# A change to a kernel

A Trainium2 kernel in raw Bass. Each change is traced through the code before it is run; then its result is given, and at the end why.

## The inputs

From the reference program:

~~~python
D_MODEL = 1024
BATCH = 1
SEQ = 256
DEPTH = 2
CONV_WIDTH = D_MODEL // 2
CONV_GROUPS = 8
CONV_K = 3
HEAD_DIM = 64
ATT_WIDTH = D_MODEL - CONV_WIDTH
ATT_HEADS = ATT_WIDTH // HEAD_DIM
IN_WIDTH = 3 * CONV_WIDTH + 3 * ATT_WIDTH
MOBA_BLOCK = 256
MOBA_TOPK = 3
QUERY_CHUNK = 32
ROPE_THETA = 10000.0
N_GROUPS = 4
EXPERTS_PER_GROUP = 4
N_EXPERTS = N_GROUPS * EXPERTS_PER_GROUP
TOP_K_IN_GROUP = 2
D_FF_EXPERT = D_MODEL // 4
EPS = 1e-6
NEG = -1e30
kernel_name = "hymba_conv_moba_hmoe_adaln"
_drawn_inputs = setup_inputs
def setup_inputs(seed: int = 0) -> dict:
    key = jax.random.key(seed)
    ks = jax.random.split(key, 24)
    f32 = jnp.float32
    D, L = D_MODEL, DEPTH
    def nrm(k, shape, s):
        return jax.random.normal(k, shape, f32) * s
    x = jax.random.normal(ks[0], (BATCH, SEQ, D), f32)
    c = jax.random.normal(ks[1], (BATCH, D), f32)
    offset = jax.random.randint(ks[2], (BATCH, 1), 0, 4096, dtype=jnp.int32)
    positions = offset + jnp.arange(SEQ, dtype=jnp.int32)[None, :]
    return {
        "x": x,
        "c": c,
        "positions": positions,
        "norm1_g": 1.0 + nrm(ks[3], (L, D), 0.02),
        "norm2_g": 1.0 + nrm(ks[4], (L, D), 0.02),
        "w_ada": nrm(ks[5], (L, D, 6 * D), 0.5 * D ** -0.5),
        "b_ada": nrm(ks[6], (L, 6 * D), 0.02),
        "w_in": nrm(ks[7], (L, D, IN_WIDTH), D ** -0.5),
        "conv_w": nrm(ks[8], (L, CONV_K, CONV_WIDTH), CONV_K ** -0.5),
        "q_norm_g": 1.0 + nrm(ks[9], (L, HEAD_DIM), 0.02),
        "k_norm_g": 1.0 + nrm(ks[10], (L, HEAD_DIM), 0.02),
        "conv_out_g": 1.0 + nrm(ks[11], (L, CONV_WIDTH), 0.02),
        "attn_out_g": 1.0 + nrm(ks[12], (L, ATT_WIDTH), 0.02),
        "w_out": nrm(ks[13], (L, D, D), D ** -0.5),
        "w_router_group": nrm(ks[14], (L, D, N_GROUPS), D ** -0.5),
        "b_router_group": nrm(ks[15], (L, N_GROUPS), 0.01),
        "w_router_expert": nrm(ks[16], (L, D, N_EXPERTS), D ** -0.5),
        "b_router_expert": nrm(ks[17], (L, N_EXPERTS), 0.01),
        "w_gate": nrm(ks[18], (L, N_EXPERTS, D, D_FF_EXPERT), D ** -0.5),
        "w_up": nrm(ks[19], (L, N_EXPERTS, D, D_FF_EXPERT), D ** -0.5),
        "w_down": nrm(ks[20], (L, N_EXPERTS, D_FF_EXPERT, D), D_FF_EXPERT ** -0.5),
    }
def setup_inputs(seed=0):
    import zlib
    import numpy as np
    out = dict(_drawn_inputs(seed))
    spreads = {}
    factors = {'norm1_g': 4.453,
     'norm2_g': 4.272,
     'q_norm_g': 8.0,
     'k_norm_g': 8.0,
     'conv_out_g': 6.026,
     'attn_out_g': 6.671,
     'b_router_group': 6.695,
     'b_router_expert': 8.0}
    for name, (base, spread) in spreads.items():
        noise = np.random.default_rng([zlib.crc32(name.encode()), seed]).standard_normal(out[name].shape)
        drawn = base * np.exp(spread * noise) if base else spread * noise
        out[name] = __import__('jax').numpy.asarray(drawn.astype(out[name].dtype))
    for name, factor in factors.items():
        out[name] = (out[name] * factor).astype(out[name].dtype)
    return out
~~~

## The kernel

This version passes the check below. Parts that the changes do not touch are left out, as marked.

~~~python
from contextlib import ExitStack
import concourse.bass as bass
import numpy as np
from concourse import mybir
ALU = mybir.AluOpType
ACT = mybir.ActivationFunctionType
AX = mybir.AxisListType
F32 = mybir.dt.float32
F32R = mybir.dt.float32r
I32 = mybir.dt.int32
P = 128
EPS = 1e-6
# ... lines 13 to 20 left out
RING = 6
RAW = 10
SUM_FROM = 4
SLOTS = 64
PAIR_BANK = (0, 2, 0, 2)
PASSES = ((0, 0), (0, 1), (1, 0))
def trunk(nc, x, c, positions, norm1_g, norm2_g, w_ada, b_ada, w_in, conv_w, q_norm_g, k_norm_g,
          conv_out_g, attn_out_g, w_out, w_rg, b_rg, w_re, b_re, w_gate, w_up, w_down, out):
    _, S, D = x.shape
    L = norm1_g.shape[0]
    CW = conv_out_g.shape[1]
    AW = attn_out_g.shape[1]
    HD = q_norm_g.shape[1]
    H = AW // HD
    NE, _, F = w_gate.shape[1:]
# ... lines 36 to 38 left out
    T = S // P
    KD = D // P
# ... lines 41 to 46 left out
    HALVES = 32
# ... lines 48 to 56 left out
    with ExitStack() as ctx:
        def sb(name, shape, dt=F32):
            return ctx.enter_context(nc.sbuf_tensor(name, shape, dt))
        def sem(name):
            return ctx.enter_context(nc.semaphore(name))
        ps = ctx.enter_context(nc.psum_tensor("ps", [P, 8, 512], F32))
        raw = sb("raw", [P, RAW, 2048])
        whi = sb("whi", [P, RING, 1024], F32R)
        wlo = sb("wlo", [P, RING, 1024], F32R)
        mod_rows = sb("mod_rows", [P, 512])
        gates = sb("gates", [P, 2, D])
        res = sb("res", [P, T, D])
        act_hi = sb("act_hi", [P, KD, S], F32R)
        act_lo = sb("act_lo", [P, KD, S], F32R)
# ... lines 71 to 78 left out
        hf = wflat[:, 0:KD * S].rearrange("p (k s) -> p k s", k=KD)
# ... lines 80 to 84 left out
        rowsel2 = sb("rowsel2", [P, 2])
# ... lines 86 to 90 left out
        mod_col = sb("mod_col", [P, 2, KD, 8 * L])
# ... lines 92 to 101 left out
        mod_t = sb("mod_t", [P, 2, 2, KD])
        stat = sb("stat", [P, 64])
        before = sb("before", [P, P])
# ... lines 105 to 123 left out
        xn_hi = act_hi[:, :, :].rearrange("p k s -> p (k s)").rearrange("p (t d) -> p t d", t=T)
        xn_lo = act_lo[:, :, :].rearrange("p k s -> p (k s)").rearrange("p (t d) -> p t d", t=T)
        hg = (qkT[:, :, :, :].rearrange("p w c s -> p (w c) s"),
              cbc[:, :, :, :].rearrange("p a c s -> p (a c) s"))
        sel = whi[:, 0:2, :]
        selT = wlo[:, 0:2, :].rearrange("p a (b s) -> p (a b) s", s=P)
        y_pair = (whi[:, 2, :], wlo[:, 2, :])
        y_spare = (whi[:, 5, :], wlo[:, 5, :])
# ... lines 132 to 157 left out
        hi_done = sem("hi_done")
        lo_done = sem("lo_done")
        unit_used = sem("unit_used")
# ... lines 161 to 166 left out
        mod_sum = sem("mod_sum")
        mod_read = sem("mod_read")
        mod_ready = sem("mod_ready")
# ... lines 170 to 172 left out
        rstd_ready = sem("rstd_ready")
        xn_ready = [sem(f"xn_ready{t}") for t in range(T)]
        xn_upper = sem("xn_upper")
        xT_done = sem("xT_done")
# ... lines 177 to 184 stand in the diff
        proj_evac = sem("proj_evac")
        qk_sum = sem("qk_sum")
        qk_root = sem("qk_root")
        rope_done = sem("rope_done")
# ... lines 189 to 257 left out
        for l in range(L):
            chunks += [("G", l), ("M", l), ("A", l + 1)] if l + 1 < L else [("G1", l), ("M", l), ("G2", l)]
        chunk_of = {q: i for i, q in enumerate(chunks)}
        steps_before = [sum(1 for kind, _ in chunks[:i] if kind[0] != "G") for i in range(len(chunks))]
        gates_before = [sum(1 for kind, _ in chunks[:i] if kind[0] == "G") for i in range(len(chunks))]
        chunk_units = [4 if kind in ("A0", "A1", "G1", "G2") else KD for kind, _ in chunks]
        pe_steps = [SUM_FROM + 1 if kind == "M" else n for (kind, _), n in zip(chunks, chunk_units)]
# ... lines 265 to 269 left out
        def slot(n):
            return (n + 1) % RING
        stream = [("a", 0, k) for k in range(4)] + [("w", 0, 0), ("w", 0, 1)]
        stream += [("a", 1, 0), ("a", 1, 1), ("w", 0, 2), ("a", 1, 2), ("a", 1, 3)]
        for l in range(L):
            stream += [("w", l, u) for u in range(3 if l == 0 else 2, 11)]
            g, late = chunk_of[("G" if l + 1 < L else "G1", l)], chunk_of[("A", l + 1) if l + 1 < L else ("G2", l)]
            stream += [("a", g, k) for k in range(chunk_units[g])]
            stream += [("w", l, u) for u in range(11, 14)]
            stream += [("a", chunk_of[("M", l)], k) for k in range(0, 4)]
            stream.append(("w", l, 14))
            stream += [("a", chunk_of[("M", l)], k) for k in range(4, KD)]
# ... lines 282 to 296 left out
        for unit in stream:
            if unit[0] == "x":
                continue
# ... lines 300 to 307 left out
        def _(sp):
            def load(unit):
# ... lines 310 to 312 left out
                if kind == "a":
                    which, layer = chunks[l]
                    row = ada_v[layer, :, i, :]
                    if which in ("A0", "A1"):
                        c0 = 512 * int(which == "A1")
                        for j in range(2):
                            sp.dma_start(dst.rearrange("p (j v n) -> p j v n", j=2, v=2)[:, j, :, :],
                                         ada_v[layer, :, 2 * i + j, 0:2 * D].rearrange("p (v n) -> p v n", v=2)
                                         [:, :, c0:c0 + 512]).then_inc(raw_full[r], 16)
                        return
                    if which in ("G1", "G2"):
                        c0 = (2 if which == "G1" else 5) * D
# ... lines 325 to 332 left out
                elif kind == "w" and i < 12:
                    blk, half = in_unit(i)
                    step = 2 if unit == ("w", 0, 0) else 4
                    for k0 in range(0, 4, step):
                        sp.dma_start(dst.rearrange("p (k n) -> p k n", k=4)[:, k0:k0 + step, :],
                                     win_v[l, :, 4 * half + k0:4 * half + k0 + step, blk * 512:(blk + 1) * 512]
                                     ).then_inc(w_rest if k0 else raw_full[r], 16)
                elif kind == "w":
                    s, half = (i - 12) // 2, i % 2
                    sp.dma_start(dst.rearrange("p (k n) -> p k n", k=2),
                                 wout_v[l, s, :, 2 * half:2 * half + 2, :]).then_inc(raw_full[r], 16)
# ... lines 344 to 351 left out
            def wait_free(unit):
# ... lines 353 to 357 left out
                elif kind == "w":
                    sp.wait_ge(lo_done, HALVES * l + 2 * i + 2)
# ... lines 360 to 390 left out
            for t in range(T):
                for n in range(2):
                    cols = slice(n * 512, (n + 1) * 512)
# ... lines 394 to 397 left out
        def _(pool):
# ... lines 399 to 429 left out
            pool.wait_ge(mod_ready, 2)
# ... lines 431 to 442 left out
            for l in range(L - 1):
                pool.wait_ge(mod_sum, steps_before[chunk_of[("G", l)]])
                for g in range(2):
                    c0 = (3 * g + 2) * D
                    pool.dma_start(mod_rows[64 * g:64 * g + 33:32, :],
                                   b_ada[l, c0:c0 + D].rearrange("(h n) -> h n", h=2)).then_inc(gate_bias, 16)
                pool.wait_ge(gate_row_ready, l + 1)
                pool.dma_start(gate_line[l], mod_rows[0:97:32, :]).then_inc(gate_out, 16)
# ... lines 451 to 456 left out
            for g, kind in enumerate(("G1", "G2")):
                pool.wait_ge(mod_sum, steps_before[chunk_of[(kind, L - 1)]])
                c0 = (3 * g + 2) * D
                pool.dma_start(mod_rows[0:97:32, 0:256],
                               b_ada[L - 1, c0:c0 + D].rearrange("(h n) -> h n", h=4)).then_inc(gate_bias, 16)
                pool.wait_ge(gate_row_ready, L + g)
                line = gate_line[L - 1, 2 * g:2 * g + 2].rearrange("r n -> (r n)")
                pool.dma_start(line.rearrange("(h n) -> h n", h=4), mod_rows[0:97:32, 0:256]).then_inc(gate_out, 16)
# ... lines 465 to 469 left out
        def _(act):
            steps = [0]
            def link(ins):
                steps[0] += 1
                ins.then_inc(act_step, 1)
                act.wait_ge(act_step, steps[0])
# ... lines 476 to 484 left out
            def split_half(l, i):
                n = HALVES * l + i
# ... lines 487 to 491 left out
                if n >= RING:
                    act.wait_ge(unit_used, n - RING + 1)
                if l > 0 and i < RING and slot(n) < 3:
                    act.wait_ge(scatter_done, (NP + 1) * l)
                elif l > 0 and i == 2:
                    act.wait_ge(scatter_done, (NP + 1) * l - 2)
                act.activation(whi[:, slot(n), :], raw[:, r, (i % 2) * 1024:(i % 2 + 1) * 1024], ACT.Copy
                               ).then_inc(hi_done, 1)
# ... lines 500 to 502 left out
            def ada_out(kind, l):
                q = chunk_of[(kind, l)]
                act.wait_ge(ada_used, units_before[q + 1])
                if q > 0:
                    act.wait_ge(mod_sum, steps_before[q])
                if kind == "M":
                    act.wait_ge(gate_full, 16 * (l + 1))
                act.activation(mod_rows[:, :], ps[:, 6, :], ACT.Copy).then_inc(mod_evac, 1)
            def root(m, t):
                act.wait_ge(rstd_sum, T * m + t + 1)
# ... lines 513 to 526 stand in the diff
            eps_col = stat[:, 63:64]
            act.wait_ge(crep_ready, 1)
            link(act.activation(stat[:, 40:40 + KD], c_col[:, :], ACT.Silu))
            act.activation(c_rep[:, :, :], stat[:, 40:40 + KD].unsqueeze(2).to_broadcast([P, KD, 32]),
                           ACT.Copy).then_inc(crep_ready, 1)
# ... lines 532 to 540 left out
            for bank in (2, 3):
                act.wait_ge(xT_done, bank + 1)
                ins = act.activation(hf[:, 2 * bank:2 * bank + 2, :],
# ... lines 544 to 547 left out
            for bank in (2, 3):
                split_half(0, 4 + bank)
                act.wait_ge(mod_ready, 2)
                act.wait_ge(hf_raw, 1)
                for j in (2 * bank, 2 * bank + 1):
                    ins = act.activation(hf[:, j, :], hf[:, j, :], ACT.Identity, scale=mod_t[:, 0, 1, j:j + 1],
                                         bias=mod_t[:, 0, 0, j:j + 1])
                ins.then_inc(hf_act, 1)
            for l in range(L):
                n0 = HALVES * l
# ... lines 558 to 568 left out
                def qk_out(w):
                    act.wait_ge(unit_used, n0 + 8 + 2 * w)
# ... lines 571 to 575 left out
                def exps(u):
                    act.wait_ge(max_ready, 4 * l + u + 1)
                    for h in (2 * u, 2 * u + 1):
                        for t in range(T):
                            cols = slice(0, P) if t == 0 else slice(P, 384)
# ... lines 581 to 598 left out
                act.wait_ge(unit_used, n0 + 12)
# ... lines 600 to 603 left out
                act.wait_ge(unit_used, n0 + 16)
# ... lines 605 to 629 left out
                act.wait_ge(unit_used, n0 + 24)
# ... lines 631 to 640 left out
                for j in range(KC):
                    ins = act.activation(hf[:, KC + j, :], ps[:, 4 + j // 2, (j % 2) * S:(j % 2 + 1) * S],
# ... lines 643 to 645 left out
                ada_out("M", l)
# ... lines 647 to 665 left out
                act.wait_ge(mod_ready, m + 2)
                for pair, bank in ((1, 5), (3, 1)):
# ... lines 668 to 672 left out
                    ins.then_inc(hf_act, 1)
# ... lines 674 to 700 left out
                def y_high(p):
                    for n in range(2):
# ... lines 703 to 705 left out
                        cols = slice(n * 512, (n + 1) * 512)
# ... lines 707 to 737 left out
                with act.If(act.value_load(over_i[0:1, l:l + 1], min_val=0, max_val=1) > 0):
                    act.wait_ge(x_in, l + 1)
                    for k in range(KD):
                        ins = act.activation(hfx[:, k, :], ps[:, k // 2, (k % 2) * S:(k % 2 + 1) * S],
                                             ACT.Identity, scale=mod_t[:, 1, 1, k:k + 1],
                                             bias=mod_t[:, 1, 0, k:k + 1])
# ... lines 744 to 755 left out
        def _(dve):
            steps = [0]
            def link(ins):
                steps[0] += 1
                ins.then_inc(dve_step, 1)
                dve.wait_ge(dve_step, steps[0])
# ... lines 762 to 766 left out
            def split_half(l, i):
                n = HALVES * l + i
                dve.wait_ge(hi_done, n + 1)
                dve.tensor_tensor(wlo[:, slot(n), :],
                                  raw[:, ring_slot[("w", l, i // 2)], (i % 2) * 1024:(i % 2 + 1) * 1024],
                                  whi[:, slot(n), :].bitcast(F32), ALU.subtract).then_inc(lo_done, 1)
# ... lines 773 to 775 left out
            def square_sum(t, cols, out):
                return dve.tensor_tensor_reduce(out=tokmaj[:, t, cols], in0=res[:, t, cols], in1=res[:, t, cols],
                                                scale=1.0, scalar=0.0, op0=ALU.mult, op1=ALU.add,
# ... lines 779 to 788 left out
            dve.memset(rowsel2[:, :], 0.0)
            link(dve.memset(rowsel[:, :], 0.0))
            for i in range(4):
                dve.memset(rowsel2[32 * i:32 * i + 1, i % 2:i % 2 + 1], 1.0)
# ... lines 793 to 800 left out
            link(dve.tensor_scalar(ang[:, 1, :, :], ang[:, 0, :, :], 1.0 / (2 * np.pi), TOP_MAGIC,
                                   ALU.mult, ALU.add))
            link(dve.tensor_scalar(ang[:, 2, :, :], ang[:, 1, :, :], -TOP_MAGIC, None, ALU.add))
            for part in (TWO_PI_A, TWO_PI_B, TWO_PI_C):
                link(dve.scalar_tensor_tensor(out=ang[:, 0, :, :], in0=ang[:, 2, :, :], scalar=-float(part),
                                              in1=ang[:, 0, :, :], op0=ALU.mult, op1=ALU.add))
            link(dve.tensor_scalar(ang[:, 1, :, :], ang[:, 0, :, :], float(np.pi / 2), None, ALU.add))
            link(dve.tensor_scalar(ang[:, 2, :, :], ang[:, 1, :, :], float(np.pi), None, ALU.is_gt))
            link(dve.scalar_tensor_tensor(out=ang[:, 1, :, :], in0=ang[:, 2, :, :], scalar=-float(2 * np.pi),
                                          in1=ang[:, 1, :, :], op0=ALU.mult, op1=ALU.add))
# ... lines 811 to 814 left out
            for t in range(T):
                square_sum(t, slice(0, D), stat[:, t:t + 1]).then_inc(rstd_sum, 1)
            dve.wait_ge(const_ready, 5)
            dve.tensor_copy(slots[:, :], slots_i)
            dve.tensor_tensor(r_sum[:, :], ident[:, 0:NR], ident[:, 32:32 + NR], ALU.add).then_inc(rsum_ready, 1)
            for i in (2, 3):
                dve.wait_ge(rsum_ready, i - 1)
                dve.tensor_tensor(r_sum[:, :], r_sum[:, :], ident[:, 32 * i:32 * i + NR], ALU.add
                                  ).then_inc(rsum_ready, 1)
            for t in range(T):
                token_scale(0, t)
            dve.wait_ge(lines_T, 1)
            dve.tensor_copy(mod_col[:, :, :, :],
# ... lines 828 to 842 stand in the diff
                dve.wait_ge(mod_sum, step + 1)
                dve.tensor_tensor(mod_t[:, h, :, :].rearrange("p v (a j) -> p v a j", a=2),
# ... lines 845 to 851 stand in the diff
            def gate_row(kind, l):
                q = chunk_of[(kind, l)]
                width = 512 if kind == "G" else 256
                dve.wait_ge(ada_used, units_before[q + 1])
                dve.wait_ge(gate_bias, 32 * (L - 1) + 16 * (gates_before[q] - L + 2) if kind != "G" else 32 * (l + 1))
                dve.tensor_tensor(mod_rows[:, 0:width], ps[:, 6, 0:width], mod_rows[:, 0:width], ALU.add
# ... lines 858 to 880 stand in the diff
            for l in range(L):
                n0 = HALVES * l
                if l > 0:
                    for t in range(T):
# ... lines 885 to 891 stand in the diff
                    dve.wait_ge(gqk_in, 32)
                    dve.wait_ge(crep_ready, 4)
                for w in range(2):
                    for s in range(2):
                        for half in range(2):
                            hs = slice(half * HH, half * HH + HH)
# ... lines 898 to 903 left out
                def head_squares(w):
                    dve.wait_ge(proj_evac, 5 * l + 1 + w)
                    cols = slice(w * AW, (w + 1) * AW)
# ... lines 907 to 909 left out
                    dve.tensor_reduce(stat[:, 4:36].rearrange("p (t w h) -> p w t h", t=T, w=2)[:, w, :, :],
                                      squares.rearrange("p (t h d) -> p t h d", t=T, d=HD),
                                      AX.X, ALU.add).then_inc(qk_sum, 1)
# ... lines 913 to 918 left out
                for t in range(T):
# ... lines 920 to 932 left out
                    dve.tensor_tensor(q4[:, :, 0, :], xc[:, :, 0, :], xs[:, :, 1, :], ALU.subtract)
                    ins = dve.tensor_tensor(q4[:, :, 1, :], xc[:, :, 1, :], xs[:, :, 0, :], ALU.add)
# ... lines 935 to 938 left out
                def softmax_max(u):
# ... lines 940 to 942 left out
                    link(dve.scalar_tensor_tensor(out=rows, in0=ps[:, b0:b0 + 2, 0:384], scalar=SCALE,
                                                  in1=mask[:, :].unsqueeze(1).to_broadcast([P, 2, 384]),
                                                  op0=ALU.mult, op1=ALU.add))
                    for t in range(T):
                        cols = slice(0, P) if t == 0 else slice(P, 384)
# ... lines 948 to 962 left out
                dve.wait_ge(unit_used, n0 + 20)
# ... lines 964 to 970 left out
                for j in range(KC):
                    taps = [mix_col[:, j, 2 * L + 3 * l + k:2 * L + 3 * l + k + 1] for k in range(3)]
                    link(dve.tensor_scalar(cc[:, j, :], cg[:, j, 0:S], taps[0], None, ALU.mult))
                    for k in (1, 2):
                        link(dve.scalar_tensor_tensor(out=cc[:, j, :], in0=cg[:, j, k:k + S], scalar=taps[k],
                                                      in1=cc[:, j, :], op0=ALU.mult, op1=ALU.add))
# ... lines 977 to 979 left out
                dve.tensor_tensor(cb[:, 0:2, :], cb[:, 0:2, :], cb[:, 2:4, :], ALU.add).then_inc(csq_added, 1)
# ... lines 981 to 991 left out
                link(dve.tensor_copy(act_hi[:, 0:KC, :], cc))
                dve.tensor_tensor(act_lo[:, 0:KC, :], cc, act_hi[:, 0:KC, :].bitcast(F32),
                                  ALU.subtract).then_inc(ymc_ready, 1)
# ... lines 995 to 997 left out
                for t in range(T):
                    ins = dve.tensor_tensor_reduce(out=tokmaj[:, t, AW:2 * AW], in0=tokmaj[:, t, 0:AW],
                                                   in1=tokmaj[:, t, 0:AW], scale=1.0, scalar=0.0,
                                                   op0=ALU.mult, op1=ALU.add, accum_out=stat[:, t:t + 1])
# ... lines 1002 to 1009 left out
                def add_units(ks):
                    for k in ks:
                        unit = ("a", chunk_of[("M", l)], k)
# ... lines 1013 to 1025 left out
                dve.tensor_tensor(act_lo[:, KC:KD, :], hf[:, KC:KD, :], act_hi[:, KC:KD, :].bitcast(F32),
                                  ALU.subtract).then_inc(yma_ready, 1)
# ... lines 1028 to 1044 left out
                dve.wait_ge(unit_used, n0 + 32)
# ... lines 1046 to 1049 left out
                dve.tensor_tensor(stat[:, 1:2], stat[:, 60:61], stat[:, 61:62], ALU.add).then_inc(rstd_sum, 1)
# ... lines 1051 to 1056 left out
                dve.wait_ge(mod_ready, m + 2)
# ... lines 1058 to 1064 left out
                for t in range(T):
                    dve.wait_ge(xhi_ready, T * l + t + 1)
                    dve.tensor_tensor(xn_lo[:, t, :], tokmaj[:, t, :], xn_hi[:, t, :].bitcast(F32),
                                      ALU.subtract).then_inc(xlo_ready, 1)
# ... lines 1069 to 1114 left out
                dve.tensor_tensor(stat[:, 36:38], col(54), col(52), ALU.subtract).then_inc(rexp_in, 1)
# ... lines 1116 to 1131 left out
                link(dve.tensor_tensor(combine[:, :, :], oh1[:, :, :], oh2[:, :, :], ALU.add))
                pairs = combine[:, :, :].rearrange("p t (e i) -> p t e i", i=2)
                link(dve.tensor_copy(comb_parts[:, :, :, 0, :], pairs))
                dve.tensor_tensor(comb_parts[:, :, :, 1, :], pairs, comb_parts[:, :, :, 0, :].bitcast(F32),
                                  ALU.subtract).then_inc(comb_ready, 1)
                dve.wait_ge(cw_done, l + 1)
                for i in range(2):
                    rows = slice(SLOTS * i, SLOTS * (i + 1))
                    parts = ps[rows, 2, 0:4 * NP].rearrange("p (e a i) -> p e a i", a=2, i=2)
                    ins = dve.tensor_reduce(cw[rows, :], parts[:, :, :, i], AX.X, ALU.add)
                link(ins)
                def y_parts(p):
                    if l + 1 == L and p == 0:
                        dve.wait_ge(gate_full, 16 * (L + 1))
                    for n in range(2):
# ... lines 1147 to 1149 left out
                        cols = slice(n * 512, (n + 1) * 512)
                        dve.tensor_tensor(y_f[:, cols], ps[:, 2 + n, :], gates[:, 1, cols], ALU.mult
                                          ).then_inc(yg_ready, 1)
                    for n in range(2):
                        dve.wait_ge(yhi_ready, 2 * (NP * l + p) + n + 1)
                        cols = slice(n * 512, (n + 1) * 512)
                        y_hi, y_lo = y_spare if p == NP - 2 else y_pair
                        dve.tensor_tensor(y_lo[:, cols], y_f[:, cols], y_hi[:, cols].bitcast(F32), ALU.subtract
# ... lines 1158 to 1174 left out
                def moe_row(t):
                    dve.wait_ge(scatter_done, (NP + 1) * l + (NP + t if l + 1 < L else NP + 1 + 2 * t))
                    row = res[:, t, :].rearrange("p (a b) -> p a b", a=2)
                    return dve.tensor_tensor(row, row, ps[:, 4 + 2 * t:6 + 2 * t, :], ALU.add)
                def last_half_row(t, n):
                    dve.wait_ge(scatter_done, (NP + 1) * l + NP + 2 * t + n)
                    row = res[:, t, n * 512:(n + 1) * 512]
                    return dve.tensor_tensor(row, row, ps[:, 4 + 2 * t + n, :], ALU.add)
                dve.wait_ge(over_known, l + 1)
                with dve.If(dve.value_load(over_i[0:1, l:l + 1], min_val=0, max_val=1) > 0):
# ... lines 1185 to 1197 left out
                    for t in range(T):
                        x_link(dve.tensor_tensor(y_f.rearrange("p (a b) -> p a b", a=2), ps[:, 4 + 2 * t:6 + 2 * t, :],
                                                 gates[:, 1, :].rearrange("p (a b) -> p a b", a=2), ALU.mult))
                        dve.tensor_tensor(res[:, t, :], res[:, t, :], y_f, ALU.add).then_inc(x_added, 1)
# ... lines 1202 to 1218 left out
        def _(pe):
            def ada_acc(kind, l, ks):
                q = chunk_of[(kind, l)]
                if ks[0] == 0 and q > 0:
                    pe.wait_ge(mod_evac, steps_before[q])
                    if gates_before[q]:
                        pe.wait_ge(gate_row_ready, gates_before[q])
                for k in ks:
                    unit = ("a", q, k)
                    pe.wait_ge(raw_full[ring_slot[unit]], landed[unit])
                    if kind in ("G1", "G2"):
                        for j in range(2):
                            for i in range(4):
                                c0 = j * D + 256 * i
                                ins = pe.matmul(ps[32 * i:32 * i + 32, 6, 0:256], c_rep[:, 2 * k + j, :],
                                                raw[:, ring_slot[unit], c0:c0 + 256],
# ... lines 1235 to 1237 left out
                        continue
                    for i in range(4):
                        row = 2 * k + i // 2 if q < 2 else k
                        ins = pe.matmul(ps[32 * i:32 * i + 32, 6, :], c_rep[:, row, :],
                                        raw[:, ring_slot[unit], i * 512:(i + 1) * 512],
                                        start=(k == 0), stop=(kind != "M" and k == chunk_units[q] - 1),
# ... lines 1244 to 1247 left out
                for i in range(4):
                    ins = pe.matmul(ps[32 * i:32 * i + 32, 6, :], ones[:, 0:32], acc[:, i * 512:(i + 1) * 512],
                                    start=False, stop=True, skip_group_check=True)
                ins.then_inc(ada_used, 1)
# ... lines 1252 to 1267 stand in the diff
                ins.then_inc(mod_sum, 1)
            def spin(bank, n):
                for _ in range(n):
                    pe.matmul(ps[:, bank, 0:P], ident[:, :], ones[:, :], start=True, stop=True)
# ... lines 1272 to 1279 left out
                            ins = pe.transpose(ps[:, bank, (j % 2) * S + t * P:(j % 2) * S + (t + 1) * P],
                                               tokmaj[:, t, j * P:(j + 1) * P], ident[:, :])
                        if t == T - 1:
                            ins.then_inc(xT_done, 1)
# ... lines 1284 to 1290 stand in the diff
                        if m % 2 and t == T - 1 and pair == 2:
                            pe.wait_ge(xn_upper, m // 2 + 1)
                        for j in (2 * pair, 2 * pair + 1):
                            ins = pe.transpose(ps[:, bank, (j % 2) * S + t * P:(j % 2) * S + (t + 1) * P],
# ... lines 1295 to 1297 left out
            acts = (act_hi, act_lo)
            def wait_half(l, i):
                n = HALVES * l + i
                pe.wait_ge(lo_done, n + 1)
                return whi[:, slot(n), :], wlo[:, slot(n), :]
            pe.wait_ge(const_ready, 2)
            spin(5, 20)
# ... lines 1305 to 1308 left out
            for h in range(2):
                for k in range(KD):
                    rows = mod_lines[:, k * P:(k + 1) * P] if h == 0 else mod_lines[:, (k // 4) * 512 + k % 4:
                                                                                  (k // 4 + 1) * 512:4]
                    c0 = 8 * L * (KD * h + k)
                    pe.transpose(ps[:, 4, c0:c0 + 8 * L], rows, ident[0:8 * L, 0:8 * L])
            for j in range(KC):
                c0 = 16 * L * KD + 5 * L * j
                ins = pe.transpose(ps[:, 4, c0:c0 + 5 * L], mix_rows[:, j * P:(j + 1) * P],
                                   ident[0:5 * L, 0:5 * L])
            ins.then_inc(lines_T, 1)
            ada_acc("A0", 0, range(1, 3))
            first_transposes((0, 1))
# ... lines 1322 to 1341 stand in the diff
                            for j in range(KC):
                                for p, (pa, pw) in enumerate(PASSES):
                                    ins = pe.matmul(ps[:, bank + j // 2, (j % 2) * S:(j % 2 + 1) * S],
                                                    w[pw][:, kk * 512 + j * P:kk * 512 + (j + 1) * P],
                                                    acts[pa][:, k, :], start=(k == 0 and p == 0 and j % 2 == 0),
                                                    stop=(k == KD - 1 and p == 2), skip_group_check=True)
                        else:
                            for t in range(T):
                                for p, (pa, pw) in enumerate(PASSES):
                                    ins = pe.matmul(ps[:, bank + t, :], acts[pa][:, k, t * P:(t + 1) * P],
                                                    w[pw][:, kk * 512:(kk + 1) * 512],
                                                    start=(k == 0 and p == 0), stop=(k == KD - 1 and p == 2))
                    ins.then_inc(unit_used, 1)
                for u in range(6):
                    i, part = u % 3, u // 3
                    if l == 0 and i == 2 and part == 0:
                        pe.wait_ge(hf_raw, 1)
# ... lines 1359 to 1365 stand in the diff
                        in_half(2 * u + half, (4, 0, 2)[i], 4 * part + 2 * half, i == 2)
                        if l == 0 and u == 2 and half == 0:
                            first_cols(1)
                    if l == 0 and u == 1:
# ... lines 1370 to 1383 left out
                def scores(u):
                    for h, bank, _ in heads(u):
                        rows = slice((h % 2) * HD, (h % 2) * HD + HD)
                        for t in range(T):
                            cols = slice(0, P) if t == 0 else slice(P, 384)
# ... lines 1389 to 1398 left out
                def values(a):
                    for h in range(4 * a, 4 * a + 4):
                        p = work[:, h // 4, h % 4, :]
                        vs = slice(h * HD, (h + 1) * HD)
                        c0 = 2 * HD * (h % 4)
                        y0, y1 = slice(c0, c0 + HD), slice(c0 + HD, c0 + 2 * HD)
# ... lines 1405 to 1409 left out
                for half in range(4):
                    in_half(12 + half, 4, 2 * half, True)
                gate_kind = "G" if l + 1 < L else "G1"
                half_units = chunk_units[chunk_of[(gate_kind, l)]] // 2
# ... lines 1414 to 1422 left out
                for half in range(3):
                    in_half(16 + half, 4, 2 * half, True)
# ... lines 1425 to 1432 left out
                for half in range(3):
                    in_half(20 + half, 4, 2 * half, False)
# ... lines 1435 to 1437 left out
                ada_acc("M", l, range(0, 2))
# ... lines 1439 to 1446 left out
                ada_acc("M", l, range(2, SUM_FROM))
                def out_half(s, half, t, ns):
                    w = wait_half(l, 24 + 4 * s + half)
                    k = 4 * s + half
                    for p, (pa, pw) in enumerate(PASSES):
                        for n in ns:
                            ins = pe.matmul(ps[:, 2 * t + n, :], acts[pa][:, k, t * P:(t + 1) * P],
# ... lines 1454 to 1457 left out
                for half in range(4):
                    for t in (1, 0) if half == 0 else (0, 1):
                        if half == 0 and t == 0:
                            pe.wait_ge(yatt_raw, 2 * (l + 1))
                        ins = out_half(0, half, t, (0, 1))
                    ins.then_inc(unit_used, 1)
                    if half == 1:
# ... lines 1465 to 1472 left out
                for half in range(4):
                    ins = out_half(1, half, 0, (0, 1))
                ins.then_inc(row_done, 1)
                ada_sum(l)
                for half in range(4):
                    ins = out_half(1, half, 1, (0,))
                ins.then_inc(row_done, 1)
                ada_cols("M", l)
                for half in range(4):
                    out_half(1, half, 1, (1,)).then_inc(unit_used, 1)
# ... lines 1483 to 1493 left out
                for k in range(KD):
                    if k % 2 == 0:
                        if k % 4 == 0:
                            pe.wait_ge(hf_dve, 2 * l + k // 4 + 1)
                        else:
                            pe.wait_ge(hf_act, 6 * l + 4 + k // 4 + 1)
# ... lines 1500 to 1540 left out
                def gate_up(p, h):
# ... lines 1542 to 1549 left out
                    for kk in range(4):
# ... lines 1551 to 1553 left out
                        for i in range(2):
                            c0 = (p % 2) * P + i * SLOTS
# ... lines 1556 to 1565 left out
                def down(p):
# ... lines 1567 to 1573 left out
                    for n in range(2):
                        if p > 0:
                            pe.wait_ge(yg_ready, 2 * (E - 1) + n + 1)
                        for kk in range(2):
                            for i in range(2):
                                c0 = kk * D + n * 512
# ... lines 1580 to 1609 left out
                if l + 1 < L:
                    pe.wait_ge(mod_ready, m + 3)
# ... lines 1612 to 1653 left out
                def every_expert():
                    pe.wait_ge(yg_ready, 2 * NP * (l + 1))
                    for k in range(KD):
                        for t in range(T):
                            c0 = (k % 2) * S + t * P
# ... lines 1659 to 1662 left out
                    for e in range(NE):
                        loads = X_LOADS * l + 16 * 5 * e
                        for half in range(2):
                            pe.wait_ge(x_full, loads + 32 * (half + 1))
# ... lines 1667 to 1674 left out
                        for t in range(T):
                            for kk in range(2):
                                c0 = (2 * t + kk) * P
# ... lines 1678 to 1681 left out
                        for t in range(T):
                            for kk in range(2):
                                for n in range(2):
                                    c0 = kk * D + n * 512
# ... lines 1686 to 1722 left out
~~~

## The check

Each version is built for the chip and then run in the instruction-level simulator with its race detector on. The run must end, and the outputs must be finite and agree with the reference within bounds. A version can fail by a data race, a semaphore race, a deadlock, NaN or inf, wrong values, a read of memory that it has not written, or a refusal by the build. The simulator fills memory that was never written with NaN and refuses most reads of bytes that still belong to an earlier tile. The race detector takes semaphore waits and drains, with what follows from them, as order. Queue order serves between TensorE's matmuls and transposes, except in the row-tile case below; on another engine it does not order a compute instruction's write after an earlier compute instruction's read, whatever the distance. It also counts as data races, when nothing orders them, two engines on one PSUM bank and 32-partition quadrant, reads included; two matmuls from different row tiles of one tiling mode into one bank and quadrant; and two Pool instructions in which different Q7 cores both read or both write the same 16 partitions, the cores being counted from each operand's start partition. A wait on an engine's compute instruction covers its earlier compute instructions. Most reads of SBUF or PSUM bytes last written under another tensor's name are refused, padding included.

## Change 1, to the kernel above

~~~diff
--- before.py
+++ after.py
@@ -177,8 +177,10 @@
         hf_raw = sem("hf_raw")
         hf_act = sem("hf_act")
         hf_dve = sem("hf_dve")
+        sum_first = sem("sum_first")
+        mod_first = sem("mod_first")
         hf_first = sem("hf_first")
-        act_first = sem("act_first")
+        first_parts = sem("first_parts")
         act_ready = sem("act_ready")
         xhi_ready = sem("xhi_ready")
         xlo_ready = sem("xlo_ready")
@@ -513,14 +515,19 @@
                 act.activation(stat[:, 2 + t:3 + t], stat[:, t:t + 1], ACT.Sqrt, scale=1.0 / D,
                                bias=eps_col).then_inc(rstd_root, 1)
             def norm_evac(m, banks):
-                act.wait_ge(mod_ready, m + 2 if m > 0 else 1)
+                if m > 0:
+                    act.wait_ge(mod_ready, m + 2)
                 for bank in banks:
+                    if m == 0 and bank == 0:
+                        act.wait_ge(mod_first, 1)
+                    elif m == 0:
+                        act.wait_ge(mod_ready, 1)
                     act.wait_ge(xT_done, 4 * m + bank + 1)
                     for j in (2 * bank, 2 * bank + 1):
                         ins = act.activation(hf[:, j, :], ps[:, bank, (j % 2) * S:(j % 2 + 1) * S],
                                              ACT.Identity, scale=mod_t[:, m % 2, 1, j:j + 1],
                                              bias=mod_t[:, m % 2, 0, j:j + 1])
-                        if j == 0 and m % 2 == 0:
+                        if j == 0:
                             ins.then_inc(hf_first, 1)
                     ins.then_inc(hf_act, 1)
             act.wait_ge(c_landed, 16)
@@ -828,15 +835,39 @@
                             ps[:, 4, 0:16 * L * KD].rearrange("p (h k r) -> p h k r", h=2, k=KD))
             link(dve.tensor_copy(mix_col[:, :, :], ps[:, 4, 16 * L * KD:16 * L * KD + 5 * L * KC]
                                  .rearrange("p (j r) -> p j r", j=KC)))
-            def first_modulation(a):
-                dve.wait_ge(mod_sum, a + 1)
-                ks = slice(4 * a, 4 * a + 4)
-                dve.tensor_tensor(mod_t[:, 0, :, ks], ps[:, 7, 0:8].rearrange("p (j v) -> p v j", v=2),
-                                  mod_col[:, 0, ks, 0:2].rearrange("p j v -> p v j"), ALU.add).then_inc(mod_read, 1)
-                dve.wait_ge(mod_read, a + 1)
-                dve.scalar_tensor_tensor(out=mod_t[:, 0, 1, ks], in0=mod_t[:, 0, 1, ks], scalar=1.0,
-                                         in1=mod_col[:, 0, ks, 6 * L], op0=ALU.add, op1=ALU.mult
-                                         ).then_inc(mod_ready, 1)
+            def first_columns(k0, k1, c0):
+                dve.tensor_tensor(mod_t[:, 0, :, k0:k1],
+                                  ps[:, 7, c0:c0 + 2 * (k1 - k0)].rearrange("p (j v) -> p v j", v=2),
+                                  mod_col[:, 0, k0:k1, 0:2].rearrange("p j v -> p v j"), ALU.add
+                                  ).then_inc(mod_read, 1)
+            def first_scale(k0, k1):
+                return dve.scalar_tensor_tensor(out=mod_t[:, 0, 1, k0:k1], in0=mod_t[:, 0, 1, k0:k1], scalar=1.0,
+                                                in1=mod_col[:, 0, k0:k1, 6 * L], op0=ALU.add, op1=ALU.mult)
+            def first_modulation():
+                dve.wait_ge(sum_first, 1)
+                first_columns(0, 2, 0)
+                dve.wait_ge(mod_read, 1)
+                first_scale(0, 2).then_inc(mod_first, 1)
+                dve.wait_ge(mod_sum, 1)
+                first_columns(2, 4, 4)
+                dve.wait_ge(mod_read, 2)
+                first_scale(2, 4).then_inc(mod_ready, 1)
+            def second_modulation():
+                dve.wait_ge(mod_sum, 2)
+                first_columns(4, 8, 0)
+                dve.wait_ge(mod_read, 3)
+                first_scale(4, 8).then_inc(mod_ready, 1)
+            def first_activation_parts(l):
+                dve.wait_ge(hf_first, l + 1)
+                dve.tensor_copy(act_hi[:, 0, :], hf[:, 0, :]).then_inc(first_parts, 1)
+                dve.wait_ge(first_parts, 3 * l + 1)
+                dve.tensor_tensor(act_lo[:, 0, :], hf[:, 0, :], act_hi[:, 0, :].bitcast(F32), ALU.subtract
+                                  ).then_inc(first_parts, 1)
+                dve.wait_ge(hf_act, 6 * l + 1)
+                dve.tensor_copy(act_hi[:, 1, :], hf[:, 1, :]).then_inc(first_parts, 1)
+                dve.wait_ge(first_parts, 3 * l + 3)
+                dve.tensor_tensor(act_lo[:, 1, :], hf[:, 1, :], act_hi[:, 1, :].bitcast(F32), ALU.subtract
+                                  ).then_inc(act_ready, 1)
             def modulation(kind, l):
                 h = 0 if kind == "A" else 1
                 step = steps_before[chunk_of[(kind, l)]]
@@ -845,7 +876,7 @@
                                   ps[:, 7, 0:16].rearrange("p (j v a) -> p v a j", j=4, v=2),
                                   mod_col[:, h, :, 6 * l + 3 * h:6 * l + 3 * h + 2]
                                   .rearrange("p (a j) v -> p v a j", a=2), ALU.add).then_inc(mod_read, 1)
-                dve.wait_ge(mod_read, step + 1)
+                dve.wait_ge(mod_read, step + 2)
                 dve.scalar_tensor_tensor(out=mod_t[:, h, 1, :], in0=mod_t[:, h, 1, :], scalar=1.0,
                                          in1=mod_col[:, h, :, (6 + h) * L + l], op0=ALU.add, op1=ALU.mult
                                          ).then_inc(mod_ready, 1)
@@ -858,23 +889,19 @@
                                   ).then_inc(gate_row_ready, 1)
             def activation_parts(l, banks):
                 for bank in banks:
-                    if bank == 0:
-                        dve.wait_ge(hf_first, l + 1)
-                        link(dve.tensor_copy(act_hi[:, 0, :], hf[:, 0, :]))
-                        dve.tensor_tensor(act_lo[:, 0, :], hf[:, 0, :], act_hi[:, 0, :].bitcast(F32),
-                                          ALU.subtract).then_inc(act_first, 1)
                     dve.wait_ge(hf_act, 6 * l + bank + 1)
-                    js = slice(2 * bank + int(bank == 0), 2 * bank + 2)
+                    js = slice(2 * bank, 2 * bank + 2)
                     link(dve.tensor_copy(act_hi[:, js, :], hf[:, js, :]))
                     dve.tensor_tensor(act_lo[:, js, :], hf[:, js, :], act_hi[:, js, :].bitcast(F32),
                                       ALU.subtract).then_inc(act_ready, 1)
-            first_modulation(0)
+            first_modulation()
+            first_activation_parts(0)
             split_half(0, 0)
-            activation_parts(0, range(2))
+            activation_parts(0, range(1, 2))
             split_half(0, 1)
             for u in range(1, 3):
                 split(0, u)
-            first_modulation(1)
+            second_modulation()
             for bank in (2, 3):
                 split_half(0, 4 + bank)
                 activation_parts(0, range(bank, bank + 1))
@@ -885,7 +912,8 @@
                         token_scale(2 * l, t)
                     split_half(l, 2)
                 if l > 0:
-                    activation_parts(l, range(4))
+                    first_activation_parts(l)
+                    activation_parts(l, range(1, 4))
                     for i in range(3, 8):
                         split_half(l, i)
                 if l == 0:
@@ -1252,16 +1280,18 @@
             def first_cols(a):
                 pe.wait_ge(mod_evac, a + 1)
                 if a > 0:
-                    pe.wait_ge(mod_read, a)
+                    pe.wait_ge(mod_read, 2)
                 for j in range(4):
                     ins = pe.matmul(ps[:, 7, 2 * j:2 * j + 2], mod_rows[:, j * P:(j + 1) * P], rowsel2[:, :],
                                     start=True, stop=True)
+                    if a == 0 and j == 1:
+                        ins.then_inc(sum_first, 1)
                 ins.then_inc(mod_sum, 1)
             def ada_cols(kind, l):
                 q = chunk_of[(kind, l)]
                 pe.wait_ge(mod_evac, steps_before[q] + 1)
                 if steps_before[q] > 0:
-                    pe.wait_ge(mod_read, steps_before[q])
+                    pe.wait_ge(mod_read, steps_before[q] + 1)
                 for j in range(4):
                     rows = mod_rows[:, j * P:(j + 1) * P] if kind == "A" else mod_rows[:, j::4]
                     ins = pe.matmul(ps[:, 7, 4 * j:4 * j + 4], rows, rowsel[:, :], start=True, stop=True)
@@ -1284,7 +1314,7 @@
             def transposes(m, banks=(0, 1, 2, 3)):
                 for t in range(T):
                     if m == 2 * L - 1 and t > 0:
-                        pe.wait_ge(mod_read, steps_before[chunk_of[("M", L - 1)]] + 1)
+                        pe.wait_ge(mod_read, steps_before[chunk_of[("M", L - 1)]] + 2)
                         spin(7, 4)
                     pe.wait_ge(xn_ready[t], m + 1)
                     for pair, bank in enumerate(banks):
@@ -1322,20 +1352,34 @@
             ada_acc("A0", 0, range(3, 4))
             first_cols(0)
             first_transposes((2, 3))
-            spin(5, 6)
             def layer(l):
                 n0 = HALVES * l
                 if l > 0:
                     transposes(2 * l)
-                    spin(5, 4)
+                    spin(5, 1)
+                def first_half(bank):
+                    n = HALVES * l
+                    wh, wl = whi[:, slot(n), :], wlo[:, slot(n), :]
+                    pe.wait_ge(hi_done, n + 1)
+                    for k in range(2):
+                        for pa in range(2):
+                            if k == 1 and pa == 1:
+                                pe.wait_ge(act_ready, 4 * l + 1)
+                            else:
+                                pe.wait_ge(first_parts, 3 * l + 2 * k + pa + 1)
+                            for t in range(T):
+                                pe.matmul(ps[:, bank + t, :], acts[pa][:, k, t * P:(t + 1) * P],
+                                          wh[:, k * 512:(k + 1) * 512], start=(k == 0 and pa == 0), stop=False)
+                    pe.wait_ge(lo_done, n + 1)
+                    for k in range(2):
+                        for t in range(T):
+                            ins = pe.matmul(ps[:, bank + t, :], act_hi[:, k, t * P:(t + 1) * P],
+                                            wl[:, k * 512:(k + 1) * 512], start=False, stop=False)
+                    ins.then_inc(unit_used, 1)
                 def in_half(n, bank, k0, by_channel):
                     w = wait_half(l, n)
                     for kk in range(2):
                         k = k0 + kk
-                        if n == 0 and kk == 0:
-                            pe.wait_ge(act_first, l + 1)
-                        elif n == 0:
-                            pe.wait_ge(act_ready, 4 * l + 1)
                         if l == 0 and n == 4 and kk == 1:
                             ada_acc("A1", 0, range(2, 4))
                         if by_channel:
@@ -1359,7 +1403,10 @@
                     elif i == 2 and part == 0:
                         pe.wait_ge(act_ready, 4 * l + 4)
                     for half in range(2):
-                        if i == 0 and u + half > 0:
+                        if u == 0 and half == 0:
+                            first_half(4)
+                            continue
+                        if i == 0:
                             pe.wait_ge(act_ready, 4 * l + 2 * part + half + 1)
                         elif i == 1 and part == 0 and half == 0:
                             pe.wait_ge(act_ready, 4 * l + 2)
~~~

### Trace

1. Hunks in order.
- Semaphores: `sum_first`, `mod_first`, `first_parts` added, `act_first` removed.
- `norm_evac` (ACT): for m = 0, bank 0 waits `mod_first`, other banks `mod_ready` 1; `hf_first` is incremented at j == 0 for every m.
- DVE: `first_modulation` is split into columns 0:2 and 2:4, reading `ps[:, 7, 0:4]` and `ps[:, 7, 4:8]`; `second_modulation` reads `ps[:, 7, 0:8]`; new `first_activation_parts`.
- `modulation`: `mod_read` wait becomes `step + 2`.
- `activation_parts` loses its bank 0 case; the call order changes around `split_half(0, 0)`.
- Layers l > 0 call `first_activation_parts(l)`, then banks 1 to 3.
- PE `first_cols`: `sum_first` at j == 1, `mod_read` wait 2; `ada_cols` wait +1.
- `transposes`: `mod_read` wait +2.
- `spin(5, 6)` removed, `spin(5, 4)` shortened to 1; new `first_half(4)` into banks 4 and 5; `in_half` loses its n == 0 waits.
- The u loop calls `first_half(4)` at u = 0, half = 0.

2. PE side of bank 7, `first_cols(0)`. Four matmuls `ps[:, 7, 2 * j:2 * j + 2]`, with stationary `mod_rows[:, j * P:(j + 1) * P]` of 128 columns, so each output spans partitions 0 to 127, all four quadrants.
- j = 0 writes columns 0:2.
- j = 1 writes columns 2:4 and increments `sum_first` to 1.
- j = 2 writes columns 4:6, with no wait before it.
- j = 3 writes columns 6:8 and increments `mod_sum` to 1.

The only wait in the call for a = 0 is `pe.wait_ge(mod_evac, a + 1)`, ahead of the loop.

3. DVE side of bank 7. `dve.wait_ge(sum_first, 1)` then `first_columns(0, 2, 0)` reads `ps[:, 7, 0:4]` on all 128 partitions. The data is complete: the wait covers j = 0 and j = 1. Is this read ordered against matmuls j = 2 and j = 3?
- For the read to follow them, DVE would have to wait on `mod_sum` 1, or on a later PE increment, first. That wait, `dve.wait_ge(mod_sum, 1)`, stands after `first_scale(0, 2)`, later than the read.
- An earlier DVE wait cannot cover j = 3. The printed one ahead of it that PE signals, `dve.wait_ge(lines_T, 1)`, is met by PE transposes issued before `first_cols(0)`.
- For the read to precede them, PE would need a wait on `mod_read`, or on a later DVE increment, between j = 1 and j = 2. The loop body has none; `pe.wait_ge(mod_read, 2)` applies only for `a > 0`.

So a VectorE read and two TensorE writes touch bank 7, the same quadrants, with no order either way. The columns are disjoint (0:4 against 4:8). The Trainium skill, PSUM — Partial Sum Buffer, states that disjoint columns of one bank and quadrant still collide, and that guarding goes by bank and quadrant. The check counts two engines on one bank and quadrant as a data race. This does not depend on timing, since the detector goes by order (waits, drains and what follows from them), not by time.

4. `mod_read` counts. Increments: `first_columns` three times (1, 2, 3), where the old code had two for steps 0 and 1. `modulation` at step s then brings it to s + 2, matching `dve.wait_ge(mod_read, step + 2)`. With A0 and A1 as steps 0 and 1, the first M chunk has step 2: `ada_cols` waits 3, the read in `second_modulation`, the last earlier DVE reader of bank 7. `first_cols(1)` waits 2, the read of columns 4:8, before overwriting columns 0:8; a wait on that DVE instruction covers the read of 0:4. `transposes` waits step + 2, the last M read. All four constants shift by one as the count requires.

5. `mod_ready` and `mod_first`. `first_scale(2, 4)` gives `mod_ready` 1 and `first_scale(4, 8)` gives 2, the old totals. ACT bank 0 uses `mod_t[:, 0, :, 0:2]`, written by `first_columns(0, 2, 0)` and `first_scale(0, 2)`; `act.wait_ge(mod_first, 1)` orders them. Bank 1 uses columns 2:4 behind `mod_ready` 1. Column mapping: matmul j fills 2j:2j+2, so k = 2, 3 sit at c0 = 4. Correct indices.

6. `hf_first` without `m % 2 == 0`. Would an odd m add an increment, so that `dve.wait_ge(hf_first, l + 1)` at l = 1 is met early? That needs `norm_evac` to be called with odd m and bank 0. The printed odd-m evacuation is a separate loop, `for pair, bank in ((1, 5), (3, 1))`, two increments of `hf_act`, which with four from the even norm gives the 6 per layer. The call sites of `norm_evac` are left out, so this point is not decided by the printed lines.

7. `first_parts`, three increments per layer: 1, 2, 3 for l = 0 and 4, 5, 6 for l = 1. DVE waits 3l+1 after the copy into `act_hi[:, 0, :]` and 3l+3 after the copy into `act_hi[:, 1, :]`, each before the subtraction that reads it. PE waits:
- k = 0, pa = 0: 3l+1, `act_hi` 0.
- k = 0, pa = 1: 3l+2, `act_lo` 0.
- k = 1, pa = 0: 3l+3, `act_hi` 1.
- k = 1, pa = 1: `act_ready` 4l+1, `act_lo` 1.

`act_ready` gets one increment here and three from banks 1 to 3, still four per layer. `hf[:, 1, :]` is read behind `hf_act` 6l+1, which the j = 1 activation increments.

8. `first_half(4)`. n = 0 uses `slot(0)` = 1; n = 32 uses slot 33 % 6 = 3. `whi` is read behind `hi_done` n+1, `wlo` behind `lo_done` n+1. The products are hi·hi, lo·hi and hi·lo for k = 0, 1, the set in `PASSES`. `start` is set at k = 0, pa = 0 once per bank (4 for t = 0, 5 for t = 1), 512 columns each, and `unit_used` is incremented once, as `in_half` did. The group continues in `in_half(1, 4, 2, False)` with `start` false.

Bank 4 was read earlier by DVE for `mod_col` and `mix_col`. The old wait on `lo_done` covered that. Now `first_parts` 1 comes from a later DVE instruction and covers it equally.

9. Deadlock from the new DVE order? `first_activation_parts(0)` now precedes `split_half(0, 0)`. PE reaches `pe.wait_ge(lo_done, 1)` after `act_ready` 1, and DVE issues the split next, needing only `hi_done` 1. DVE waits `hf_first` 1 and `hf_act` 1 from ACT, which needs `mod_first` and `xT_done` 1, both produced earlier. The ACT order of `split_half` and `norm_evac` is in lines left out; ACT's `split_half(0, 0)` has no printed wait on DVE, so no cycle forms in the printed lines. The removed spins carried no waits or increments.

10. Weighing. The semaphore recounts of steps 4, 5 and 7 hold, and the new accumulation of step 8 is sound. Step 6 stays open and could matter only at layer 1. Step 3 lies in the prologue, before any projection matmul, and is unordered on every schedule: the DVE read of `ps[:, 7, 0:4]` behind `sum_first` against matmuls j = 2 and j = 3 into the same bank. The forecast is a PSUM bank conflict reported as a data race on bank 7.

Verdict before the run: it fails with a data race (chance of passing: 4 in 100).

### Result

The version failed with a data race.

~~~text
PsumBankConflict: PSUM bank conflict (core 0): DVE READ(ps) and the earlier PE WRITE(ps) both use PSUM bank 7, partitions 0-31, and nothing orders them: the earlier instruction is PE instruction #68 and engine DVE is only synchronized with PE instructions through #66.
Prior Instruction I-2961 :  PE Matmult out=[dt.float32@ps_set+3590:[[4096, 128], [1, 2]]] in=[dt.float32@rowsel2_set:[[2, 128], [1, 2]], dt.float32@mod_rows_set+384:[[512, 128], [1, 128]]] start_tensor_calc=True stop_tensor_calc=True tile_size=(128, 128) tile_position=(0, 0)  update:S[mod_sum]++1
Current Instruction I-1824 : DVE TensorTensor wait:S[sum_first]>=1 out=[dt.float32@mod_t_set:[[32, 128], [8, 2], [1, 2]]] in=[dt.float32@ps_set+3584:[[4096, 128], [1, 2], [2, 2]], dt.float32@mod_col_set:[[256, 128], [1, 2], [16, 2]]] op=AluOpType.add  update:S[mod_read]++1
~~~

## Trying a fix

Step 3 found this: PE #66 is matmul j = 1 carrying `sum_first`, and #68 is j = 3 carrying `mod_sum`. The repair must order the bank 7 read before j = 2. A PE wait on `mod_read` 1 does so and keeps the early scale.

~~~diff
--- before.py
+++ after.py
@@ -1283,4 +1283,6 @@
                     pe.wait_ge(mod_read, 2)
                 for j in range(4):
+                    if a == 0 and j == 2:
+                        pe.wait_ge(mod_read, 1)
                     ins = pe.matmul(ps[:, 7, 2 * j:2 * j + 2], mod_rows[:, j * P:(j + 1) * P], rowsel2[:, :],
                                     start=True, stop=True)
~~~

The first `first_columns` increments `mod_read` to 1 after its read, so j = 2 and j = 3 now follow it. That read needs only `sum_first`, already signalled by j = 1, so no cycle forms. The second increment follows `mod_sum` 1 and hence the new wait, so the count stays sound; no total changes. The remaining risk is a hidden fault in left-out lines, chiefly the `norm_evac` calls that decide `hf_first` at layer 1. A pass is more likely. Chance of passing: 86 in 100.

The patched version passed the check.

The run confirms that a `mod_read` wait before j = 2 satisfies the check; the patched version was not run on a chip. It cures the fault and keeps the early `first_scale(0, 2)`. It gives up the overlap: j = 2, j = 3 and `first_transposes((2, 3))` queue behind the DVE read. The forecast's "That read needs only `sum_first`" is too narrow: earlier DVE waits, `lines_T` and `const_ready` among them, must be met too. Its "must order the bank 7 read before j = 2" holds only if the read is to stay early in the same bank; a read behind `mod_sum` would be ordered as well.

## Why change 1 failed

The deciding rule comes from the message and from the Trainium skill, PSUM — Partial Sum Buffer, which agree: two engines on one bank and quadrant collide even at disjoint columns. In the passing kernel the first DVE read of these bank 7 columns stood behind `dve.wait_ge(mod_sum, a + 1)`, after all four matmuls of `first_cols`. On a chip an overlap would raise the collision error and can corrupt the read (not run).

The trace in hindsight. Step 3 decided it.

Step 6 was left open on the unprinted calls of `norm_evac`; the patched version keeps `if j == 0:`, so dropping the `m % 2 == 0` condition causes no failure in the check. Step 9 rested partly on left-out ACT lines; the patched version keeps the DVE order of step 9, the `first_half` of step 8 and the recounted `mod_read` constants of step 4, so none of them holds a second fault that the check finds.

To carry over. Where a semaphore increment is moved to the middle of a run of matmuls so that another engine can read PSUM early, check whether the matmuls after the increment write the same bank and quadrant. Disjoint columns do not separate them; another bank, or quadrants that the read does not touch, a reader's wait on the last of those matmuls, or a TensorE wait on the read before the next matmul into that bank and quadrant does.
